# A change to a kernel

A Trainium2 kernel in raw Bass. Each change is traced through the code before it is run; then its result is given, and at the end why.

## The inputs

From the reference program:

~~~python
D_MODEL = 1024
BATCH = 1
SEQ = 256
DEPTH = 1
MEM_TOKENS = 256
EPS = 1e-6
MLA_HEADS = 8
MLA_NOPE = 64
MLA_ROPE = 32
MLA_V = 64
MLA_Q_RANK = 256
MLA_KV_RANK = 128
ROPE_BASE = 10000.0
Q_BLOCK = 128
HY_WIDTH = D_MODEL - MLA_HEADS * MLA_V
HY_ORDER = 2
HY_DIRS = 2
HY_BANDS = 16
HY_EMB = 1 + 2 * HY_BANDS
HY_FFN = 64
HY_TARGET = 1e-2
HY_FAST_PCT = 0.3
HY_SLOW_PCT = 1.5
OFF_Q = 0
OFF_KV = OFF_Q + MLA_Q_RANK
OFF_KR = OFF_KV + MLA_KV_RANK
OFF_HY = OFF_KR + MLA_ROPE
IN_COLS = OFF_HY + 3 * HY_WIDTH
MEM_HEADS = 4
MEM_HEAD_DIM = D_MODEL // MEM_HEADS
N_GROUPS = 4
EXPERTS_PER_GROUP = 8
TOP_K_IN_GROUP = 2
D_EXPERT = 256
D_MIX = D_MODEL
D_LRU = D_MIX // 2
D_ATTN = D_MIX - D_LRU
N_LRU_BLOCKS = 8
LRU_BLOCK = D_LRU // N_LRU_BLOCKS
CONV_WIDTH = 4
LRU_C = 8.0
N_HEADS = 8
HEAD_DIM = D_ATTN // N_HEADS
MOBA_BLOCK = 256
MOBA_TOPK = 3
Q_CHUNK = 32
REL_BUCKETS = 32
REL_MAX_DIST = 128
N_EXPERTS = N_GROUPS * EXPERTS_PER_GROUP
EXPERT_TOPK = 2
MOE_ROWS = 128
N_MOD = 6
def setup_inputs(seed=0):
    out = dict(first_inputs(seed))
    for name, value in second_inputs(seed + 1).items():
        if name != "x":
            out[name + "_2"] = value
    return out
def setup_inputs(seed=0):
    import zlib
    import numpy as np
    out = dict(_drawn_inputs(seed))
    spreads = {}
    factors = {'q_norm_g': 2.975,
     'hy_freq': 5.737,
     'attn_out_g': 3.166,
     'hy_out_g': 2.954,
     'cross_norm_g': 8.0,
     'mem_norm_g': 5.685,
     'ffn_norm_g': 3.702,
     'b_route_group': 7.656,
     'b_route_expert': 4.25,
     'final_norm_g': 20.798,
     'b_ada_2': 3.617,
     'conv_b_2': 8.0,
     'w_gate_a_2': 3.259,
     'b_gate_a_2': 64.0,
     'b_gate_x_2': 23.312,
     'rel_bias_2': 2.814,
     'norm_lru_g_2': 94.589,
     'norm_attn_g_2': 79.118,
     'ln1_b_2': 2.69,
     'b_router_group_2': 38.42,
     'b_router_expert_2': 60.756,
     'ln2_b_2': 2.76}
    for name, (base, spread) in spreads.items():
        noise = np.random.default_rng([zlib.crc32(name.encode()), seed]).standard_normal(out[name].shape)
        drawn = base * np.exp(spread * noise) if base else spread * noise
        out[name] = __import__('jax').numpy.asarray(drawn.astype(out[name].dtype))
    for name, factor in factors.items():
        out[name] = (out[name] * factor).astype(out[name].dtype)
    return out
~~~

## The kernel

This version passes the check below. Parts that the changes do not touch are left out, as marked.

~~~python
import itertools
from contextlib import ExitStack
import concourse.bass as bass
import numpy as np
from concourse import mybir
F32 = mybir.dt.float32
F32R = mybir.dt.float32r
I32 = mybir.dt.int32
ALU = mybir.AluOpType
ACT = mybir.ActivationFunctionType
AXX = mybir.AxisListType.X
P = 128
S = 256
D = 1024
KD = D // P
TT = S // P
# ... lines 17 to 22 left out
XH, XHD = 4, 256
G, EPG = 4, 8
NE = G * EPG
FE = 256
NPAIR = 2 * S
WIN = 64
SORTED = NPAIR + WIN
NX = NPAIR // WIN
RING = 4
SLOT = 3 * KD * FE
EPS1, EPS2 = 1e-6, 1e-5
ALPHA = float(2.0 ** 0.25)
# ... lines 35 to 60 left out
def _tables():
# ... lines 62 to 71 left out
    put("iota", np.tile(np.arange(NPAIR), (P, 1)))
# ... lines 73 to 75 left out
    tok = np.arange(TT)[None, :] * P + p[:, None]
    put("negt", -(tok / S))
    put("tmask", tok != 0)
    half = ROPE // 2
# ... lines 80 to 86 left out
    scale = (NOPE + ROPE) ** -0.5
# ... lines 88 to 118 left out
UNITS = [("filt", 2048 + 2048 + 512 + 256 + 256 + 64 + 64), ("lat", KD * LAT), ("hy0", KD * HW), ("hy1", KD * HW), ("hy2", KD * HW),
# ... lines 120 to 129 left out
FEAT = S + 2 * FFN
# ... lines 131 to 169 left out
for _s, _st in (("mk", "mk"), ("mv", "mv"), ("wo", "wo"), ("mq", "mq"), ("mo", "mo")):
# ... lines 171 to 174 left out
MIX = {(0, 0): ("wpb0", 0), (0, 1): ("wpc0", 0), (1, 0): ("wpb1", 0), (1, 1): ("wpb1", 1)}
SPLIT = ["lat", "hy0", "hy1", "hy2", "mk0", "mk1", "mv0", "mv1", "wo0", "wo1", "mq0", "mq1", "mo0", "mo1",
         "win0", "win2", "win3", "win1", "win4", "wp0", "wp1"]
CHUNKS = KD // 2
# ... lines 179 to 188 stand in the diff
    for name, w in order:
        if name == tag:
            return n + (w if t is None else t + 1)
        n += w
    raise KeyError(tag)
def two_blocks(nc, A, out):
    ctx = ExitStack()
    with ctx:
# ... lines 197 to 199 left out
        def sem(name):
            if name not in made:
                made[name] = ctx.enter_context(nc.semaphore(name))
            return made[name]
        tab = sb("tab", [P, NTAB])
        col = sb("col", [P, NCOL])
        X = sb("X", [P, TT, D])
        ROW = sb("ROW", [P, TT * D])
        st = sb("st", [P, 352])
        tabi = sb("tabi", [1, 64], I32)
# ... lines 210 to 215 left out
        with ExitStack() as again:
# ... lines 217 to 219 left out
            HTf = twice("HT", [P, KD * S])
# ... lines 221 to 224 left out
        bank = [ctx.enter_context(nc.psum_tensor(f"bank{i}", [P, 512], F32)) for i in range(8)]
# ... lines 226 to 228 left out
        HT = three(HTf[:, :], KD)
        XN = three(XNf[:, :], TT)
        def T(name, rows=P):
            return tab[0:rows, TAB_AT[name]:TAB_AT[name] + dict(TABS)[name]]
        def C(name, k=0, w=1, rows=P):
            return col[0:rows, COL_AT[name] + k:COL_AT[name] + k + w]
        ident, ones, stack = T("ident"), T("ones"), T("stack")
        used = {"st": 0, "route": 0}
        def stat(n):
            used["st"] += n
            assert used["st"] <= 352
            return st[:, used["st"] - n:used["st"]]
# ... lines 241 to 273 left out
        xsT, ysT = three(area(0, KD * SORTED), KD), three(area(KD * SORTED, KD * SORTED), KD)
        at = 2 * KD * SORTED
        spare = three(area(at, 1024), 4)
        gu_sb, gu_sum, sg = area(at, 512), area(at + 512, 256), area(at + 768, 128)
        d_sb = area(at + 1024, 1024)
        xwin = area(at + 2048, 1024).rearrange("p (i k w) -> p i k w", i=2, k=KD)
        hb = three(area(at + 3328, 128), 2)
        sel, selw = three(area(at + 3584, 1024), TT), three(area(at + 4608, 1024), TT)
        swT = three(area(at + 5632, 1024), NPAIR // P)
        ytok = three(area(0, NPAIR // P * D), NPAIR // P)
        xn_high = three(area(KD * SORTED + NPAIR, 2048), TT)
# ... lines 285 to 290 stand in the diff
            used["route"] += n
            assert route_at + used["route"] <= AR
            return area(route_at + used["route"] - n, n)
        BT = three(area(0, 3072), H1)
# ... lines 295 to 314 left out
        def got(eng, stage, j=0):
            b, use = place(stage, j)
            eng.wait_ge(sem(f"bank_full{b}"), use + 1)
            return bank[b]
        def free(last, stage, j=0):
            last.then_inc(sem(f"bank_free{place(stage, j)[0]}"), 1)
        def ready(eng, stage, j=0):
            b, use = place(stage, j)
            eng.wait_ge(sem(f"bank_free{b}"), use + 1)
        def expert_banks(b):
            base = place(f"yTa{b}", 0)[0]
            at = [bank[(base + i) % 8] for i in range(6)]
# ... lines 327 to 345 left out
        def R(ap):
            return bass.AP(rounded[ap.tensor.name], ap.offset, ap.ap)
        def part_at(name, c):
            cols = (dict(UNITS + UNITS2)[name]) // KD
# ... lines 350 to 354 left out
        def high(act, name, chunks):
            arrived(act, name)
            for c in chunks:
                if c >= 2:
                    if name in ("wp0", "wp1") and c == 3:
                        got(act, f"wpa{name[2]}", 1)
                    else:
                        act.wait_ge(sem("w_used"), 2 * SPLIT.index(name) + c - 1 - (name == "wp1"))
                w, h = part_at(name, c)
                nc.scalar.activation(R(h), w, ACT.Copy).then_inc(sem("w_high"), 1)
        def low(dve, name, chunks):
            for c in chunks:
                dve.wait_ge(sem("w_high"), chunks_to(name, c))
                w, h = part_at(name, c)
                nc.vector.tensor_tensor(R(w), w, R(h), ALU.subtract).then_inc(sem("w_low"), 1)
# ... lines 370 to 372 left out
        ssq_l, rstd_l = stat(4), stat(4)
        ssq_m, rstd_m = stat(2), stat(2)
        ssq_o, rstd_o = stat(4), stat(4)
        ssq_c, rstd_c = stat(4), stat(2)
        ssq_r, rstd_r = stat(4), stat(2)
        ssq_f, sum_f, eps_f, dev_f, dev_u, scale_f = [stat(n) for n in (4, 2, 2, 2, 2, 2)]
        nmax, rsum, rinv = three(stat(16), H1), three(stat(16), H1), three(stat(16), H1)
        xmax, xsum, xinv = three(stat(8), XH), three(stat(8), XH), three(stat(8), XH)
        amax, asum, ainv = three(stat(16), H1), three(stat(16), H1), three(stat(16), H1)
        bn_ = [[stat(12) for _ in range(TT)] for _ in range(4)]
# ... lines 383 to 391 stand in the diff
        L = three(route(72), TT)
        gmx, gex, gsum, pgrp = route(2), three(route(8), TT), route(2), route(2)
        ohg, cand4, i1g = three(route(8), TT), three(route(8), TT), route(2)
# ... lines 395 to 399 left out
        counts, starts, incl, nx, xincl, xex, cm64 = [route(32) for _ in range(7)]
        pos1, pos2 = route(2), route(2)
        pair_w = route(NPAIR // P)
        mk8, tm8, mk8b = [three(route(NX * NE), NX) for _ in range(3)]
# ... lines 404 to 407 left out
        def _(sp):
            def load(i, src, width):
                vacated(sp, i)
                sp.dma_start(ring[:, slot(i), 0:width], src).then_inc(sem(f"slot_full{slot(i)}"), 16)
            def experts(b):
                base = MOE_AT[b]
                w = W_MOE[b]
                for e in range(RING):
                    load(base + e, w[e, :, 0:GU], GU)
                    sp.dma_start(ring[:, slot(base + e), GU:SLOT], w[e, :, GU:SLOT]
                                 ).then_inc(sem(f"slot_down{e}"), 16)
                with sp.Fori(RING, NE - RING + 1, RING) as e0:
                    for r in range(RING):
                        s = slot(base + r)
                        src = w[bass.ds(e0 + r, 1)].rearrange("a p f -> p (a f)")
                        sp.wait_ge(sem(f"gu_done{b + 1}"), e0 + (r - RING + 1))
                        sp.dma_start(ring[:, s, 0:GU], src[:, 0:GU]).then_inc(sem(f"slot_full{s}"), 16)
                        sp.wait_ge(sem(f"down_done{b + 1}"), e0 + (r - RING + 1))
                        sp.dma_start(ring[:, s, GU:SLOT], src[:, GU:SLOT]).then_inc(sem(f"slot_down{r}"), 16)
                s = slot(base)
                sp.wait_ge(sem("routed"), b + 1)
                n = sp.value_load(tabi[0:1, 48:49], min_val=0, max_val=NX - 1)
                sp.wait_ge(sem(f"down_done{b + 1}"), NE - RING + 1)
                with sp.If(n > 0):
                    with sp.Fori(0, n) as j:
                        e = sp.value_load(tabi[0:1, bass.ds(40 + j, 1)], min_val=0, max_val=NE - 1)
                        sp.wait_ge(sem(f"extra_down{b + 1}"), j + 1)
                        sp.dma_start(ring[:, s, :], w[bass.ds(e, 1)].rearrange("a p f -> p (a f)")
                                     ).then_inc(sem(f"extra_w{b + 1}"), 16)
                return n
            at = dict(UNITS)["filt"] - FEAT
            for t in range(TT):
                sp.dma_start(X[:, t, :], A["x"][t * P:(t + 1) * P, :]).then_inc(sem(f"x_in{t}"), 16)
            sp.dma_start(tab[:, 0:P], A["tab"][:, 0:P]).then_inc(sem("tab"), 16)
            sp.dma_start(col[:, :], A["col"]).then_inc(sem("tab"), 16)
            sp.dma_start(ring[:, slot(0), at:at + FEAT], A["filt"][:, at:at + FEAT]).then_inc(sem("feat"), 16)
            load(PLACE["lat"], A["lat"], dict(UNITS)["lat"])
            sp.wait_ge(sem("tab"), 32)
            sp.dma_start(tab[:, P:NTAB], A["tab"][:, P:NTAB]).then_inc(sem("tab"), 16)
            sp.dma_start(ring[:, slot(0), 0:at], A["filt"][:, 0:at]).then_inc(sem(f"slot_full{slot(0)}"), 16)
            sp.dma_start(dft, A["dft"]).then_inc(sem("dft"), 16)
            for i, (name, width) in list(enumerate(UNITS))[2:]:
                load(i, A[name], width)
                if name == "hy0":
                    sp.dma_start(ROW[:, 1024:2048], bass.AP(A["hy_skip"].tensor, 0, [[0, P], [1, ORDER * HW]])
                                 ).then_inc(sem("skip"), 16)
            n = experts(0)
            for i, (name, width) in enumerate(UNITS2):
                if slot(MOE_AT[0] + NE + i) == slot(MOE_AT[0]) and i < RING:
# ... lines 457 to 463 stand in the diff
            def transposed(stage, src, n, ready_sem):
                ps = [take(pe, stage, j) for j in range(n // 2)]
                for t in range(TT):
                    pe.wait_ge(sem("normed"), upto(NORMS, ready_sem, t))
                    for k in range(n):
                        last = tr(ps[k // 2][:, (k % 2) * S + t * P:(k % 2) * S + (t + 1) * P],
                                  src[:, t, k * P:(k + 1) * P], ident)
# ... lines 471 to 482 left out
            def token_out(stage, units, x, x_low, src, banks=((0, 1), (2, 3)), between=lambda c: None):
                for name, js in zip(units, banks):
                    cols = dict(UNITS + UNITS2)[name] // KD
                    for c in range(CHUNKS):
# ... lines 487 to 492 left out
                        for t, a in sorted(itertools.product(range(TT), range(2)), key=lambda ta: ta if last_chunk else ta[::-1]):
                            k = 2 * c + a
                            tok = slice(t * P, (t + 1) * P)
# ... lines 496 to 721 left out
            def moe(b):
# ... lines 723 to 773 left out
                gu_bank, guT_bank, d_bank, dT_bank = expert_banks(b)
# ... lines 775 to 796 left out
                def step(e, r, count, first=()):
# ... lines 798 to 804 left out
                    if 0 not in first:
                        pe.wait_ge(sem(f"d_lo{b}"), e - 1)
                        pe.wait_ge(sem(f"d_hi{b}"), e - 1)
# ... lines 808 to 810 left out
                    if 1 not in first:
                        pe.wait_ge(sem(f"hb{b}"), e)
                        before = 16 * (NE // RING) * (b - 1)
                        rounds = 16 * ((e - 1) // RING + 1) if isinstance(e, int) else \
                            (e - r) * (16 // RING) + (16 if r else 0)
                        pe.wait_ge(sem(f"slot_down{(r - 1) % RING}"), rounds + before)
# ... lines 817 to 821 left out
                with pe.Fori(RING, NE - RING + 1, RING) as e0:
                    for r in range(RING):
                        c0 = 16 * ((base + r) // RING + 1)
                        step(e0 + r, r, e0 * (16 // RING) + c0)
                pe.wait_ge(sem(f"gu_sb{b}"), NE)
                gu_T().then_inc(sem(f"guT_done{b}"), 1)
                pe.wait_ge(sem(f"d_lo{b}"), NE - 1)
                pe.wait_ge(sem(f"d_hi{b}"), NE - 1)
                pe.wait_ge(sem(f"y_out{b}"), NE - 2)
                down_T().then_inc(sem(f"yT_done{b}"), 1)
# ... lines 832 to 850 stand in the diff
                        pe.wait_ge(sem(f"extra_x{b}"), j + 1)
                        pe.wait_ge(sem(f"extra_w{b}"), j * 16 + 16)
                        gate_up(xwin[:, 0], w).then_inc(sem(f"extra_gu{b}"), 1)
                        pe.wait_ge(sem(f"extra_gs{b}"), j + 1)
                        gu_T().then_inc(sem(f"extra_gT{b}"), 1)
                        pe.wait_ge(sem(f"extra_h{b}"), j + 1)
                        down(w).then_inc(sem(f"extra_down{b}"), 1)
                        pe.wait_ge(sem(f"extra_d{b}"), 2 * j + 2)
# ... lines 859 to 862 left out
                def pairs_T(stage, js):
                    for j in js:
                        pt, half = j // 2, j % 2
                        ps = take(pe, stage, j % 4)
                        for c in range(4):
                            last = tr(ps[:, c * P:(c + 1) * P], ysT[:, 4 * half + c, pt * P:(pt + 1) * P], ident)
                        full(last, stage, j % 4)
                def scatter(pt):
                    stage = (f"yTa{b}", f"yTb{b}")[pt // 2]
                    for half in range(2):
                        ready(pe, stage, 2 * (pt % 2) + half)
# ... lines 874 to 881 stand in the diff
                                full(last, f"sct{b}", 2 * t + half)
                pairs_T(f"yTa{b}", range(0, 4))
                scatter(0)
# ... lines 885 to 929 left out
            def wp_lru(u, c):
# ... lines 931 to 934 left out
                for a in range(2):
                    i = 2 * c + a
                    for t in range(TT):
                        tok = slice(t * P, (t + 1) * P)
# ... lines 939 to 944 left out
            def wp_attention(t, u, parts):
# ... lines 946 to 948 left out
                tok = slice(t * P, (t + 1) * P)
# ... lines 950 to 965 left out
                    pe.wait_ge(sem("squared"), 4)
# ... lines 967 to 980 left out
                    pe.wait_ge(sem("squared"), 7)
# ... lines 982 to 1005 left out
            pe.wait_ge(sem("squared"), 8)
# ... lines 1007 to 1012 left out
        def _(act):
            A_ = nc.scalar.activation
            steps = [0]
            def link(ins):
                steps[0] += 1
                ins.then_inc(sem("act_step"), 1)
                act.wait_ge(sem("act_step"), steps[0])
            squared = [0]
            def square(junk_, src, total):
                if squared[0]:
                    act.wait_ge(sem("squares"), squared[0])
                squared[0] += 1
                A_(junk_, src, ACT.Square, accum_out=total).then_inc(sem("squares"), 1)
            def squares(tag, src, junk_, sums, wait):
# ... lines 1027 to 1045 left out
            def hyena_conv(third):
                if third:
                    got(act, f"hyT{third - 1}", 1)
                for j in range(2):
                    ps = got(act, f"hy{third}", j)
                    for a in range(2):
                        i = 4 * third + 2 * j + a
                        A_(conv_t[:, 2 * j + a, :], ps[:, a * S:(a + 1) * S], ACT.Identity,
                           scale=C("hy_conv_w", 12 + i), bias=C("hy_conv_b", i)).then_inc(sem("mid_tap"), 1)
# ... lines 1055 to 1136 left out
            def mla_exp(h):
                ps = got(act, f"sc{h}")
                act.wait_ge(sem("neg_max"), h + 1)
                for t in range(TT):
                    last = A_(prob[:, h % 2, t, :], ps[:, t * S:(t + 1) * S], ACT.Exp, bias=nmax[:, h, t:t + 1],
                              accum_out=rsum[:, h, t:t + 1])
# ... lines 1143 to 1178 left out
            def half_squares(stage, u, t, sums):
                ready(act, stage, 2 * u + t)
                cols = slice(u * 512, (u + 1) * 512)
# ... lines 1182 to 1186 left out
                    act.wait_ge(sem("squares"), squared[0])
                    A_(dev[:, t:t + 1], sums[:, 2 + t:3 + t], ACT.Sqrt, scale=1.0 / D, bias=eps[:, t:t + 1]
                       ).then_inc(sem("dev"), 1)
# ... lines 1190 to 1211 left out
            for h in range(XH):
# ... lines 1213 to 1216 left out
                for t in range(TT):
                    last = A_(prob[:, h % 2, t, :], ps[:, t * S:(t + 1) * S], ACT.Exp, bias=xmax[:, h, t:t + 1],
                              scale=float(XHD ** -0.5), accum_out=xsum[:, h, t:t + 1])
# ... lines 1220 to 1242 left out
            def moe(b):
# ... lines 1244 to 1269 left out
                for j in range(2):
                    ps = got(act, f"swT{b}", j)
                    for a in range(2):
                        last = A_(spare[:, 2 * j + a, :], ps[:, a * S:(a + 1) * S], ACT.Copy,
                                  accum_out=pair_w[:, 2 * j + a:2 * j + a + 1])
# ... lines 1275 to 1277 left out
                gu_bank, guT_bank, d_bank, dT_bank = expert_banks(b)
                def silu(e):
                    act.wait_ge(sem(f"gsum{b}"), e + 1)
                    A_(sg, gu_sum[:, 0:2 * WIN], ACT.Silu).then_inc(sem(f"silu{b}"), 1)
                def evac_gu(e, first=False):
                    act.wait_ge(sem(f"gu_done{b}"), e + 1)
                    if not first:
                        act.wait_ge(sem(f"guT_done{b}"), e)
                    A_(gu_sb, gu_bank[:, :], ACT.Copy).then_inc(sem(f"gu_sb{b}"), 1)
                def evac_down(e, first=False):
                    act.wait_ge(sem(f"down_done{b}"), e + 1)
                    if not first:
                        act.wait_ge(sem(f"yT_done{b}"), e)
                    A_(d_sb[:, 0:512], d_bank[0][:, :], ACT.Copy).then_inc(sem(f"d_lo{b}"), 1)
                for e in range(RING):
# ... lines 1293 to 1307 stand in the diff
                    with act.Fori(0, n) as j:
                        act.wait_ge(sem(f"extra_gu{b}"), j + 1)
# ... lines 1310 to 1319 stand in the diff
                       scale=pair_w[:, j // 2:j // 2 + 1]).then_inc(sem("x_high"), 1)
            moe(1)
            def deviation(t):
                act.wait_ge(sem("moments"), t + 1)
                ready(act, "sct1", 2 * t + 1)
                A_(dev_u[:, t:t + 1], mv_[0][:, t, 1:2], ACT.Sqrt, bias=eps_f[:, t:t + 1]).then_inc(sem("dev"), 1)
# ... lines 1326 to 1334 left out
            A_(dev_f, eps_f, ACT.Sqrt, scale=float(1 / (EPS2 * ALPHA ** 2))).then_inc(sem("dev"), 1)
# ... lines 1336 to 1352 left out
            for j in range(2):
                ps = got(act, "xl", j)
                for a in range(2):
                    i = 2 * j + a
                    A_(xc[:, i, :], ps[:, a * S:(a + 1) * S], ACT.Identity, scale=C("conv_w_2", 12 + i),
                       bias=C("conv_b_2", i)).then_inc(sem("last_tap"), 1)
# ... lines 1359 to 1379 left out
            A_(th[:, :, :], th[:, :, :], ACT.Sqrt).then_inc(sem("mult"), 1)
# ... lines 1381 to 1387 left out
            def a_exp(h):
# ... lines 1389 to 1391 left out
                A_(prob2[:, h % 2, 0:P], score[:, 0:P], ACT.Exp, bias=amax[:, h, 0:1],
                   accum_out=asum[:, h, 0:1]).then_inc(sem("a_prob"), 1)
                A_(prob2[:, h % 2, P:P + S], score[:, P:P + S], ACT.Exp, bias=amax[:, h, 1:2],
                   accum_out=asum[:, h, 1:2]).then_inc(sem("a_prob"), 1)
# ... lines 1396 to 1399 left out
                A_(th[:, i, :], ps[:, 0:S], ACT.Square).then_inc(sem("squared"), 1)
# ... lines 1401 to 1406 left out
                A_(sq[:, i, :], hh[:, i, :], ACT.Square).then_inc(sem("squared"), 1)
# ... lines 1408 to 1428 left out
            A_(dev_a, eps_a, ACT.Sqrt).then_inc(sem("dev"), 1)
            def deviation_of(i, t):
                act.wait_ge(sem("moments"), MOMENTS.index((i, t)) + 1)
                A_(dev_n[i][:, t:t + 1], mv_[i][:, t, 1:2], ACT.Sqrt, bias=eps_2).then_inc(sem("dev"), 1)
            junk2 = area(14336, 1024)
            def statistics(i, t):
                link(A_(junk2, X[:, t, :], ACT.Copy, accum_out=sum_z[i, t]))
                A_(mean_z[i, t], sum_z[i, t], ACT.Copy, scale=-1.0 / D).then_inc(sem("mean"), 1)
                act.wait_ge(sem("mean"), MEANS.index((i, t)) + 1)
                link(A_(junk2, X[:, t, :], ACT.Square, bias=mean_z[i, t], accum_out=ssq_z[i, t]))
                A_(dev_n[i][:, t:t + 1], ssq_z[i, t], ACT.Sqrt, scale=1.0 / D, bias=eps_2).then_inc(sem("dev"), 1)
# ... lines 1440 to 1442 left out
                statistics(1, t)
            act.wait_ge(sem("x_mid"), 1)
            statistics(2, 0)
# ... lines 1446 to 1451 stand in the diff
            steps = [0]
            def link(ins):
                steps[0] += 1
                ins.then_inc(sem("dve_step"), 1)
                dve.wait_ge(sem("dve_step"), steps[0])
# ... lines 1457 to 1460 left out
            def normalised(tag, src, dst, rstd, done):
                dve.wait_ge(sem("roots"), upto(ROOTS, tag))
# ... lines 1463 to 1465 left out
            def moments_of(i, t):
                link(V.bn_stats(bn_[i][t][:, 0:6], X[:, t, 0:512]))
                link(V.bn_stats(bn_[i][t][:, 6:12], X[:, t, 512:1024]))
                V.bn_aggr(mv_[i][:, t, :], bn_[i][t][:, :].rearrange("p (a b) -> p a b", a=2)).then_inc(sem("moments"), 1)
            def moments(i):
# ... lines 1471 to 1600 left out
            dve.wait_ge(sem("roots"), upto(ROOTS, "lkv"))
# ... lines 1602 to 1685 left out
                        dve.wait_ge(sem("squares"), upto(SQUARES, tag, 1))
# ... lines 1687 to 1694 left out
                    dve.wait_ge(sem("dev"), DEVS.index((tag, t)) + 1)
# ... lines 1696 to 1740 left out
            def moe(b):
# ... lines 1742 to 1797 left out
                iota = T("iota")
# ... lines 1799 to 1813 left out
                if b == 2:
                    V.tensor_tensor(diag2, ident.unsqueeze(1).broadcast_to([P, KD, P]),
                                    mod[:, 40:48].unsqueeze(2).broadcast_to([P, KD, P]), ALU.mult).then_inc(sem("diag2"), 1)
                for k in range(1, KD, 2):
# ... lines 1818 to 1820 left out
                    else:
                        last = V.tensor_scalar(xsT[:, k, 0:NPAIR], ps[:, :], gain(k), shift(k), ALU.mult, ALU.add)
                    free(last, f"gx{b}", k)
                for j in range(2):
                    ps = got(dve, f"swT{b}", j)
                    x_highs[0] += 1
                    dve.wait_ge(sem("x_high"), x_highs[0])
                    sw = slice(2 * j, 2 * j + 2)
                    free(V.tensor_scalar(R(swT[:, sw, :]), three(ps[:, :], 2), 0.0, None, ALU.is_gt), f"swT{b}", j)
                V.memset(xsT[:, :, NPAIR:SORTED], 0.0).then_inc(sem("pad"), 1)
                link(V.tensor_copy(tabi[0:1, 0:NE], starts[0:1, :]))
# ... lines 1832 to 1837 stand in the diff
                    return s
                def x_window(e, i, first=False):
                    s = window(e, i)
                    if not first:
                        dve.wait_ge(sem(f"gu_done{b}"), e - 1)
                    V.tensor_copy(xwin[:, i], xsT[:, :, bass.ds(s, WIN)]).then_inc(sem(f"xwin{b}"), 1)
# ... lines 1844 to 1849 left out
                gu_bank, guT_bank, d_bank, dT_bank = expert_banks(b)
# ... lines 1851 to 1857 left out
                def hidden(e, first=False):
# ... lines 1859 to 1862 left out
                        dve.wait_ge(sem(f"down_done{b}"), e)
                    V.tensor_tensor(hb.rearrange("p a b -> p (a b)"), sg, gu_sum[:, 2 * WIN:4 * WIN], ALU.mult
                                    ).then_inc(sem(f"hb{b}"), 1)
                def evac_down(e, first=False):
# ... lines 1867 to 1895 stand in the diff
                    V.tensor_copy(tabi[0:1, 40:48], xid[r, :]).then_inc(sem(f"extra_y{b}"), 1)
# ... lines 1897 to 1906 stand in the diff
                        evac_down(e - 1, e == 1)
                def experts(first, end):
                    with dve.Fori(first, end - RING + 1, RING) as e0:
                        for q in range(RING):
                            hidden(e0 + (q - 1))
# ... lines 1912 to 1939 stand in the diff
                    stage = (f"yTa{b}", f"yTb{b}")[j // 4]
                    ps = got(dve, stage, j % 4)
                    x_highs[0] += 1
                    dve.wait_ge(sem("x_high"), x_highs[0])
                    cols = slice((j % 2) * 512, (j % 2 + 1) * 512)
                    free(V.scalar_tensor_tensor(out=R(ytok_low[:, j // 2, cols]), in0=ps[:, :],
                                                scalar=pair_w[:, j // 2:j // 2 + 1], in1=R(ytok[:, j // 2, cols]),
                                                op0=ALU.mult, op1=ALU.subtract), stage, j % 4)
            moe(1)
            def gained(j):
                ps = got(dve, "sct1", j)
                if j % 2 == 0:
                    dve.wait_ge(sem("squares"), upto(SQUARES, "f", j))
                cols = slice((j % 2) * 512, (j % 2 + 1) * 512)
                V.tensor_tensor(X[:, j // 2, cols], ps[:, :], ROW[:, cols], ALU.mult).then_inc(sem("f_gain"), 1)
            def gained_moments(t):
                dve.wait_ge(sem("f_gain"), 2 * t + 2)
                moments_of(0, t)
                dve.wait_ge(sem("squares"), upto(SQUARES, "f", 2 * t + 1))
# ... lines 1959 to 1963 left out
            def block2_start(t):
                dve.wait_ge(sem("dev"), DEVS.index((0, t)) + 1)
# ... lines 1966 to 1968 left out
            dve.wait_ge(sem("rows"), 16)
# ... lines 1970 to 1990 left out
            dve.wait_ge(sem("dev"), DEVS.index("f") + 1)
# ... lines 1992 to 2027 left out
            dve.wait_ge(sem("mult"), 1)
# ... lines 2029 to 2065 left out
            def wp_lru(u, ts):
                cols = slice(u * 512, (u + 1) * 512)
# ... lines 2068 to 2076 left out
            def wp_attention(t):
                for u in range(2):
                    cols = slice(u * 512, (u + 1) * 512)
# ... lines 2080 to 2116 left out
                    dve.wait_ge(sem("roots"), upto(ROOTS, "lru"))
# ... lines 2118 to 2132 left out
            dve.wait_ge(sem("dev"), DEVS.index("a") + 1)
            link(V.reciprocal(rstd_a[:, 0:2], dev_a))
            def root(i, t):
                dve.wait_ge(sem("dev"), DEVS.index((i, t)) + 1)
                link(V.reciprocal(rstd_n[i][:, t:t + 1], dev_n[i][:, t:t + 1]))
            def mid_norm(t):
                dve.wait_ge(sem("rows"), 48)
                dve.wait_ge(sem("mean"), MEANS.index((1, t)) + 1)
# ... lines 2141 to 2143 left out
                V.scalar_tensor_tensor(out=X[:, t, :], in0=XN[:, t, :], scalar=rstd_n[1][:, t:t + 1],
                                       in1=ROW[:, 1024:2048], op0=ALU.mult, op1=ALU.add).then_inc(sem("x_mid"), 1)
# ... lines 2146 to 2150 left out
            moments_of(2, 1)
            root(2, 0)
            V.tensor_scalar(XN[:, 0, :], X[:, 0, :], mean_z[2, 0], rstd_n[2][:, 0:1], ALU.add, ALU.mult).then_inc(sem("normed"), 1)
            root(2, 1)
            dve.wait_ge(sem("moments"), MOMENTS.index((2, 1)) + 1)
# ... lines 2156 to 2189 stand in the diff
            steps = [0]
            def link(ins):
                steps[0] += 1
                ins.then_inc(sem("pool_step"), 1)
                pool.wait_ge(sem("pool_step"), steps[0])
            order = []
            def rooted(tag):
                order.append(tag)
                assert tuple(order) == tuple(n for n, _ in ROOTS[:len(order)])
                pool.wait_ge(sem("roots"), len(order))
            def root(waits, sums, out_, width, eps, done):
                for s in waits:
                    pool.wait_ge(sem("squares"), upto(SQUARES, s))
                link(G_.tensor_scalar(out_, sums, 1.0 / width, eps, ALU.mult, ALU.add))
                G_.tensor_tensor(out_, out_, half_neg[:, 0:out_.shape[1]], ALU.pow).then_inc(sem("roots"), 1)
                rooted(done)
            def broadcast_row(dst, name, n, done):
                a = A[name]
                pool.dma_start(dst, bass.AP(a.tensor, 0, [[0, P], [1, n]])).then_inc(sem(done), 16)
            link(G_.memset(half_neg, -0.5))
            link(G_.memset(eps_2, EPS2))
            G_.memset(h2[64:65, :], 1.0).then_inc(sem("h2_one"), 1)
            pool.wait_ge(sem("h2_one"), 1)
            for n, m in enumerate((krb[:, :, :], cm[:, :, :], zero32)):
                G_.memset(m, 0.0).then_inc(sem("zeros"), 1)
# ... lines 2215 to 2224 left out
            for n in range(ORDER):
# ... lines 2226 to 2231 left out
                for t in range(TT):
                    G_.tensor_tensor(skip_z[:, t, :], Z[:, t, :], skip[:, n, :], ALU.mult).then_inc(sem("skip_z"), 1)
# ... lines 2234 to 2243 left out
            G_.memset(relb[BUCKETS:BUCKETS + 1, :], NEG).then_inc(sem("mask_row"), 1)
            pool.wait_ge(sem("mask_row"), 1)
            pool.wait_ge(sem("moments"), TT)
            pool.dma_start(ROW[:, 0:1024], A["gates_w"]).then_inc(sem("gates_w"), 16)
            for j in range(2):
                got(pool, "gx", j)
            broadcast_row(ROW[:, 0:1024], "ln1_g_2", D, "rows")
# ... lines 2251 to 2269 stand in the diff
def _padded(w, rows=P):
    out = np.zeros((rows,) + w.shape[1:], w.dtype)
    out[:w.shape[0]] = w
    return out
# ... lines 2274 to 2281 left out
def _arrays(i):
# ... lines 2283 to 2287 left out
    cols = []
# ... lines 2289 to 2303 left out
    half = ROPE // 2
# ... lines 2305 to 2340 left out
~~~

## The check

Each version is built for the chip and then run in the instruction-level simulator with its race detector on. The run must end, and the outputs must be finite and agree with the reference within bounds. A version can fail by a data race, a semaphore race, a deadlock, NaN or inf, wrong values, a read of memory that it has not written, or a refusal by the build. The simulator fills memory that was never written with NaN and refuses most reads of bytes that still belong to an earlier tile.

## Change 1, to the kernel above

~~~diff
--- before.py
+++ after.py
@@ -179,10 +179,10 @@
 PARTS = [(_s, _c) for _s in SPLIT[:-3] for _c in range(CHUNKS)] \
     + [(_s, _c) for _s, _c0 in (("win4", 0), ("wp0", 0), ("win4", 2), ("wp1", 0), ("wp0", 2), ("wp1", 2)) for _c in (_c0, _c0 + 1)]
 SQUARES = [("x", 2), ("l", 4), ("m", 2), ("ao", 2), ("z", 2), ("c", 4), ("r", 4), ("f", 4)]
-ROOTS = [(_t, 1) for _t in ("x", "lq", "lkv", "m", "ao", "z", "lru", "ln3")]
-MOMENTS = [(0, 0), (0, 1), (2, 1), (3, 0), (3, 1)]
-DEVS = [("c", 0), ("c", 1), ("r", 0), ("r", 1), (0, 0), (0, 1), "f", "a", (1, 0), (1, 1), (2, 0), (2, 1)]
-MEANS = [(1, 0), (1, 1), (2, 0)]
+ROOTS = [(_t, 1) for _t in ("x", "lq", "lkv", "m", "ao", "z", "lru")]
+MOMENTS = [(0, 0), (0, 1), (2, 1), (3, 0)]
+DEVS = [("c", 0), ("c", 1), ("r", 0), ("r", 1), (0, 0), (0, 1), "f", "a", (1, 0), (1, 1), (2, 0), (2, 1), (3, 0), (3, 1)]
+MEANS = [(1, 0), (1, 1), (2, 0), (3, 1)]
 NORMS = [(_t, 2) for _t in ("xn_x", "xn_m", "ao_n", "z_n", "xn_c", "xn_r1", "xn_u", "xn_r2")]
 def upto(order, tag, t=None):
     n = 0
@@ -285,6 +285,7 @@
         xn_low = three(area(KD * SORTED + NPAIR + 2048, 2048), TT)
         ytok_low = three(area(at + 1536, NPAIR // P * D), NPAIR // P)
         diag2, g2row = three(HTf[:, 0:1024], KD), HTf[:, 1024:2048]
+        alpha = HTf[:, 0:P]
         oneh, relb, brow = HTf[:, 0:512], HTf[:, 512:512 + H1], HTf[:, 1024:1536]
         route_at = at + 6656
         def route(n):
@@ -383,9 +384,9 @@
         mv_ = [three(stat(4), TT) for _ in range(4)]
         rstd_n = [stat(2) for _ in range(4)]
         ssq_a, rstd_a, dev_a, eps_a, eps_2, idle = [stat(n) for n in (4, 4, 2, 2, 1, 1)]
-        dev_n = [None, stat(2), stat(2)]
+        dev_n = [None, stat(2), stat(2), stat(2)]
         eps_c, dev_c, eps_r, dev_r = [bn_[1][q // 2][:, 4 + 2 * (q % 2):6 + 2 * (q % 2)] for q in range(4)]
-        sum_z, mean_z, ssq_z = [{at: bn_[at[0]][at[1]][:, q:q + 1] for at in MEANS} for q in range(3)]
+        sum_z, mean_z, ssq_z = [{at: bn_[at[0]][at[1]][:, q:q + 1] for at in MEANS} for q in (9, 10, 11)]
         sp_l, sp8 = stat(28), stat(4)
         sp8n = stat(4)
         half_neg = stat(4)
@@ -457,7 +458,12 @@
                     sp.wait_ge(sem("extra_down1"), n + 1)
                 load(MOE_AT[0] + NE + i, A[name], width)
             experts(1)
-            sp.wait_ge(sem("stored"), 16 * TT)
+            for t in range(TT):
+                for u in range(2):
+                    sp.wait_ge(sem("x_end"), 2 * t + u + 1)
+                    sp.dma_start(out[t * P:(t + 1) * P, u * 512:(u + 1) * 512], X[:, t, u * 512:(u + 1) * 512]
+                                 ).then_inc(sem("stored"), 16)
+            sp.wait_ge(sem("stored"), 32 * TT)
         @block.tensor
         def _(pe):
             mm, tr = nc.tensor.matmul, nc.tensor.transpose
@@ -832,19 +838,21 @@
                 pe.wait_ge(sem(f"hb{b}"), NE)
                 pe.wait_ge(sem(f"slot_down{RING - 1}"), 16 * (NE // RING) * b)
                 down(ring[:, slot(base + NE - 1), :]).then_inc(sem(f"down_done{b}"), 1)
+                pe.wait_ge(sem("routed"), b)
                 acc = {}
                 def start_sum(js):
                     for j in js:
                         acc[j] = take(pe, f"sct{b}", j)
-                        if b == 1:
-                            mm(acc[j][:, :], ident, X[:, j // 2, (j % 2) * 512:(j % 2 + 1) * 512], start=True, stop=False)
+                        mm(acc[j][:, :], ident if b == 1 else alpha, X[:, j // 2, (j % 2) * 512:(j % 2 + 1) * 512],
+                           start=True, stop=False)
+                if b == 2:
+                    pe.wait_ge(sem("diag2"), 2)
                 start_sum((2, 3))
+                n = pe.value_load(tabi[0:1, 48:49], min_val=0, max_val=NX - 1)
                 pe.wait_ge(sem(f"d_lo{b}"), NE)
                 pe.wait_ge(sem(f"d_hi{b}"), NE)
                 pe.wait_ge(sem(f"y_out{b}"), NE - 1)
                 down_T().then_inc(sem(f"yT_done{b}"), 1)
-                pe.wait_ge(sem("routed"), b)
-                n = pe.value_load(tabi[0:1, 48:49], min_val=0, max_val=NX - 1)
                 with pe.If(n > 0):
                     with pe.Fori(0, n) as j:
                         w = ring[:, slot(base), :]
@@ -874,8 +882,7 @@
                     for t in range(TT):
                         for half in range(2):
                             tok, cols = slice(t * P, (t + 1) * P), slice(half * 512, (half + 1) * 512)
-                            mm(acc[2 * t + half][:, :], R(swT[:, pt, tok]), R(ytok[:, pt, cols]), start=b == 2 and pt == 0,
-                               stop=False)
+                            mm(acc[2 * t + half][:, :], R(swT[:, pt, tok]), R(ytok[:, pt, cols]), start=False, stop=False)
                             last = mm(acc[2 * t + half][:, :], R(swT[:, pt, tok]), R(ytok_low[:, pt, cols]),
                                       start=False, stop=pt == NPAIR // P - 1)
                             if pt == NPAIR // P - 1:
@@ -1293,15 +1300,17 @@
                     if e >= 1:
                         silu(e - 1)
                     evac_gu(e, e == 0)
-                    if e >= 1:
+                    if e >= 1 and b == 1:
                         evac_down(e - 1, e == 1)
                 with act.Fori(RING, NE - RING + 1, RING) as e0:
                     for r in range(RING):
                         silu(e0 + (r - 1))
                         evac_gu(e0 + r)
-                        evac_down(e0 + (r - 1))
+                        if b == 1:
+                            evac_down(e0 + (r - 1))
                 silu(NE - 1)
-                evac_down(NE - 1)
+                if b == 1:
+                    evac_down(NE - 1)
                 act.wait_ge(sem("routed"), b)
                 n = act.value_load(tabi[0:1, 48:49], min_val=0, max_val=NX - 1)
                 with act.If(n > 0):
@@ -1310,10 +1319,10 @@
                         A_(gu_sb, gu_bank[:, :], ACT.Copy).then_inc(sem(f"extra_gs{b}"), 1)
                         act.wait_ge(sem(f"extra_sum{b}"), j + 1)
                         A_(sg, gu_sum[:, 0:2 * WIN], ACT.Silu).then_inc(sem(f"extra_s{b}"), 1)
-                        act.wait_ge(sem(f"extra_down{b}"), j + 2)
-                        A_(d_sb[:, 0:512], d_bank[0][:, :], ACT.Copy).then_inc(sem(f"extra_d{b}"), 1)
-                if b == 1:
-                    link(A_(dev_f, ones[:, 0:TT], ACT.Sqrt))
+                        if b == 1:
+                            act.wait_ge(sem(f"extra_down{b}"), j + 2)
+                            A_(d_sb[:, 0:512], d_bank[0][:, :], ACT.Copy).then_inc(sem(f"extra_d{b}"), 1)
+                link(A_(idle, eps_2, ACT.Sqrt))
                 for j in range(8):
                     ps = got(act, (f"yTa{b}", f"yTb{b}")[j // 4], j % 4)
                     A_(R(ytok[:, j // 2, (j % 2) * 512:(j % 2 + 1) * 512]), ps[:, :], ACT.Copy,
@@ -1446,6 +1455,22 @@
             deviation_of(2, 1)
             link(A_(idle, eps_2, ACT.Exp))
             moe(2)
+            deviation_of(3, 0)
+            z = bn_[3][1]
+            for u in range(2):
+                ps = got(act, "sct2", 2 + u)
+                A_(ysT[:, u, 0:512], ps[:, :], ACT.Copy, accum_out=z[:, u:u + 1]).then_inc(sem("squares"), 1)
+            act.wait_ge(sem("squares"), squared[0] + 2)
+            link(A_(z[:, 2:3], z[:, 0:1], ACT.Copy, scale=-1.0 / D))
+            A_(mean_z[3, 1], z[:, 1:2], ACT.Identity, scale=-1.0 / D, bias=z[:, 2:3]).then_inc(sem("mean"), 1)
+            act.wait_ge(sem("mean"), MEANS.index((3, 1)) + 1)
+            for u in range(2):
+                ps = got(act, "sct2", 2 + u)
+                A_(ysT[:, 2 + u, 0:512], ps[:, :], ACT.Square, bias=mean_z[3, 1], accum_out=z[:, 3 + u:4 + u]
+                   ).then_inc(sem("squares"), 1)
+                act.wait_ge(sem("squares"), squared[0] + 3 + u)
+            link(A_(z[:, 5:6], z[:, 3:4], ACT.Identity, scale=1.0 / D, bias=eps_2))
+            A_(dev_n[3][:, 1:2], z[:, 4:5], ACT.Sqrt, scale=1.0 / D, bias=z[:, 5:6]).then_inc(sem("dev"), 1)
         @block.vector
         def _(dve):
             V = nc.vector
@@ -1832,6 +1857,11 @@
                 dve.wait_ge(sem("pad"), b)
                 for k in range(0, KD):
                     ready(dve, f"gx{b}", k)
+                if b == 2:
+                    for j in range(2):
+                        got(dve, "g2r", j)
+                        ready(dve, "g2r", j)
+                    V.tensor_scalar(alpha, ident, ALPHA, None, ALU.mult).then_inc(sem("diag2"), 1)
                 def window(e, i, table=0):
                     s = dve.value_load(tabi[0:1, bass.ds(table + e, 1)] if not isinstance(e, int)
                                        else tabi[0:1, table + e:table + e + 1], min_val=0, max_val=NPAIR)
@@ -1867,29 +1897,38 @@
                     dve.wait_ge(sem(f"down_done{b}"), e + 1)
                     if not first:
                         dve.wait_ge(sem(f"yT_done{b}"), e)
-                    V.tensor_copy(d_sb[:, 512:1024], d_bank[1][:, :]).then_inc(sem(f"d_hi{b}"), 1)
-                def extra_windows():
-                    r = slice(0, 1)
-                    c1, s1, x1, xi1, xe1 = counts[r, :], starts[r, :], nx[r, :], xincl[r, :], xex[r, :]
+                    if b == 2:
+                        V.tensor_tensor(d_sb[:, 0:512], d_bank[0][:, :], g2row[:, 0:512], ALU.mult).then_inc(sem(f"d_lo{b}"), 1)
+                    evac_high().then_inc(sem(f"d_hi{b}"), 1)
+                def evac_high():
+                    if b == 2:
+                        return V.tensor_tensor(d_sb[:, 512:1024], d_bank[1][:, :], g2row[:, 512:1024], ALU.mult)
+                    return V.tensor_copy(d_sb[:, 512:1024], d_bank[1][:, :])
+                r = slice(0, 1)
+                c1, s1, x1, xi1, xe1 = counts[r, :], starts[r, :], nx[r, :], xincl[r, :], xex[r, :]
+                mk, tm, mb = mk8[r], tm8[r], mk8b[r]
+                slots = T("iota")[r, 0:NX].unsqueeze(2).broadcast_to([1, NX, NE])
+                def each(v):
+                    return v.unsqueeze(1).broadcast_to([1, NX, NE])
+                def extra_counts():
                     link(V.tensor_scalar(x1, c1, float(WIN), None, ALU.is_gt))
                     for k in range(2, S // WIN):
                         link(V.scalar_tensor_tensor(out=x1, in0=c1, scalar=float(k * WIN), in1=x1, op0=ALU.is_gt, op1=ALU.add))
                     link(V.tensor_tensor_scan(xi1, x1, zero32[r, :], 0.0, ALU.add, ALU.add))
                     link(V.tensor_tensor(xe1, xi1, x1, ALU.subtract))
                     link(V.tensor_scalar(cm64[r, :], c1, float(WIN), None, ALU.subtract))
-                    slots = T("iota")[r, 0:NX].unsqueeze(2).broadcast_to([1, NX, NE])
-                    def each(v):
-                        return v.unsqueeze(1).broadcast_to([1, NX, NE])
-                    mk, tm, mb = mk8[r], tm8[r], mk8b[r]
+                def extra_slots():
                     link(V.tensor_tensor(mk, slots, each(xe1), ALU.is_ge))
                     link(V.tensor_tensor(mb, slots, each(xi1), ALU.is_lt))
                     link(V.tensor_tensor(mk, mk, mb, ALU.mult))
                     link(V.tensor_tensor(tm, slots, each(xe1), ALU.subtract))
                     link(V.tensor_scalar(tm, tm, 1.0, float(WIN), ALU.add, ALU.mult))
+                def extra_starts():
                     link(V.tensor_tensor(tm, tm, each(cm64[r, :]), ALU.min))
                     link(V.tensor_tensor(tm, tm, each(s1), ALU.add))
                     link(V.tensor_tensor(tm, tm, mk, ALU.mult))
                     link(V.reduce_sum(xst[r, :], tm, AXX))
+                def extra_experts():
                     link(V.tensor_tensor(mk, mk, each(T("eid")[r, :]), ALU.mult))
                     link(V.reduce_sum(xid[r, :], mk, AXX))
                     V.tensor_copy(tabi[0:1, 32:40], xst[r, :]).then_inc(sem(f"extra_down{b}"), 1)
@@ -1897,10 +1936,18 @@
                     V.tensor_copy(tabi[0:1, 48:49], xi1[:, NE - 1:NE]).then_inc(sem("routed"), 1)
                 x_window(0, 0, True)
                 x_window(1, 1, True)
-                for e in range(RING):
+                for e in range(2 * RING):
                     if e >= 1:
                         hidden(e - 1, e == 1)
                         x_window(e + 1, (e + 1) % 2)
+                    if e == RING:
+                        extra_counts()
+                    elif e == RING + 1:
+                        extra_slots()
+                    elif e == RING + 2:
+                        extra_starts()
+                    elif e == RING + 3:
+                        extra_experts()
                     if e >= 2:
                         y_window(e - 2, e == 2)
                     if e >= 1:
@@ -1912,28 +1959,36 @@
                             x_window(e0 + (q + 1), (q + 1) % 2)
                             y_window(e0 + (q - 2))
                             evac_down(e0 + (q - 1))
-                experts(RING, NE // 2)
-                extra_windows()
-                experts(NE // 2, NE)
+                def extra_x(j):
+                    s = dve.value_load(tabi[0:1, bass.ds(32 + j, 1)], min_val=0, max_val=NPAIR)
+                    V.tensor_copy(xwin[:, 0], xsT[:, :, bass.ds(s, WIN)]).then_inc(sem(f"extra_x{b}"), 1)
+                experts(2 * RING, NE)
                 hidden(NE - 1)
+                dve.wait_ge(sem("routed"), b)
+                n = dve.value_load(tabi[0:1, 48:49], min_val=0, max_val=NX - 1)
+                dve.wait_ge(sem(f"gu_done{b}"), NE - 1)
+                dve.wait_ge(sem(f"xwin{b}"), NE + 1)
+                extra_x(0)
                 y_window(NE - 2)
                 evac_down(NE - 1)
                 y_window(NE - 1)
                 dve.wait_ge(sem(f"y_out{b}"), NE)
-                dve.wait_ge(sem(f"xwin{b}"), NE + 1)
-                n = dve.value_load(tabi[0:1, 48:49], min_val=0, max_val=NX - 1)
                 with dve.If(n > 0):
                     with dve.Fori(0, n) as j:
                         s = dve.value_load(tabi[0:1, bass.ds(32 + j, 1)], min_val=0, max_val=NPAIR)
-                        dve.wait_ge(sem(f"extra_down{b}"), j + 1)
-                        V.tensor_copy(xwin[:, 0], xsT[:, :, bass.ds(s, WIN)]).then_inc(sem(f"extra_x{b}"), 1)
                         dve.wait_ge(sem(f"extra_gT{b}"), j + 1)
                         gate_sum().then_inc(sem(f"extra_sum{b}"), 1)
                         dve.wait_ge(sem(f"extra_s{b}"), j + 1)
+                        dve.wait_ge(sem(f"extra_down{b}"), j + 1)
                         V.tensor_tensor(hb.rearrange("p a b -> p (a b)"), sg, gu_sum[:, 2 * WIN:4 * WIN],
                                         ALU.mult).then_inc(sem(f"extra_h{b}"), 1)
+                        dve.wait_ge(sem(f"extra_x{b}"), j + 1)
+                        extra_x(j + 1)
                         dve.wait_ge(sem(f"extra_down{b}"), j + 2)
-                        V.tensor_copy(d_sb[:, 512:1024], d_bank[1][:, :]).then_inc(sem(f"extra_d{b}"), 1)
+                        if b == 2:
+                            V.tensor_tensor(d_sb[:, 0:512], d_bank[0][:, :], g2row[:, 0:512], ALU.mult
+                                            ).then_inc(sem(f"extra_d{b}"), 1)
+                        evac_high().then_inc(sem(f"extra_d{b}"), 1)
                         dve.wait_ge(sem(f"extra_yT{b}"), j + 1)
                         y_add(s).then_inc(sem(f"extra_y{b}"), 1)
                 for j in range(8):
@@ -2156,34 +2211,28 @@
             V.tensor_scalar(XN[:, 1, :], X[:, 1, :], mv_[2][:, 1, 0:1], rstd_n[2][:, 1:2],
                             ALU.subtract, ALU.mult).then_inc(sem("normed"), 1)
             norm_done("xn_r2")
-            def full_layer_norm(i, rows, done, before=lambda t: None):
-                for t in range(TT):
-                    before(t)
-                    moments_of(i, t)
-                    dve.wait_ge(sem("rows"), rows)
-                    dve.wait_ge(sem("moments"), MOMENTS.index((i, t)) + 1)
-                    link(V.scalar_tensor_tensor(out=X[:, t, :], in0=X[:, t, :], scalar=mv_[i][:, t, 0:1],
-                                                in1=ROW[:, 0:1024], op0=ALU.subtract, op1=ALU.mult))
-                dve.wait_ge(sem("roots"), upto(ROOTS, f"ln{i}"))
-                for t in range(TT):
-                    V.scalar_tensor_tensor(out=X[:, t, :], in0=X[:, t, :], scalar=rstd_n[i][:, t:t + 1],
-                                           in1=ROW[:, 1024:2048], op0=ALU.mult, op1=ALU.add).then_inc(sem(done), 1)
-                for t in range(TT):
-                    dve.wait_ge(sem(done), t + 1)
             moe(2)
-            got(dve, "g2r", 1)
-            mixf = diag2.rearrange("p a b -> p (a b)")[:, 0:512]
-            for j in range(2):
-                ready(dve, "g2r", j)
-            def moe_residual(t):
+            dve.wait_ge(sem("rows"), 80)
+            def last_norm(t, mean, sub):
                 for u in range(2):
-                    j = 2 * t + u
-                    ps = got(dve, "sct2", j)
-                    free(V.tensor_tensor(mixf, ps[:, :], g2row[:, u * 512:(u + 1) * 512], ALU.mult), "sct2", j)
-                    ready(dve, "sct2", j)
-                    x = X[:, t, u * 512:(u + 1) * 512]
-                    link(V.scalar_tensor_tensor(out=x, in0=x, scalar=ALPHA, in1=mixf, op0=ALU.mult, op1=ALU.add))
-            full_layer_norm(3, 80, "x_end", moe_residual)
+                    ps = got(dve, "sct2", 2 * t + u)
+                    cols = slice(u * 512, (u + 1) * 512)
+                    link(V.scalar_tensor_tensor(out=X[:, t, cols], in0=ps[:, :], scalar=mean,
+                                                in1=ROW[:, cols], op0=sub, op1=ALU.mult))
+                root(3, t)
+                for u in range(2):
+                    cols = slice(u * 512, (u + 1) * 512)
+                    V.scalar_tensor_tensor(out=X[:, t, cols], in0=X[:, t, cols], scalar=rstd_n[3][:, t:t + 1],
+                                           in1=ROW[:, 1024 + u * 512:1536 + u * 512], op0=ALU.mult, op1=ALU.add
+                                           ).then_inc(sem("x_end"), 1)
+            for u in range(2):
+                ps = got(dve, "sct2", u)
+                link(V.bn_stats(bn_[3][0][:, 6 * u:6 * u + 6], ps[:, :]))
+            V.bn_aggr(mv_[3][:, 0, :], bn_[3][0][:, :].rearrange("p (a b) -> p a b", a=2)).then_inc(sem("moments"), 1)
+            dve.wait_ge(sem("moments"), MOMENTS.index((3, 0)) + 1)
+            last_norm(0, mv_[3][:, 0, 0:1], ALU.subtract)
+            dve.wait_ge(sem("mean"), MEANS.index((3, 1)) + 1)
+            last_norm(1, mean_z[3, 1], ALU.add)
         @block.gpsimd
         def _(pool):
             G_ = nc.gpsimd
@@ -2251,19 +2300,9 @@
             broadcast_row(ROW[:, 1024:2048], "ln1_b_2", D, "rows")
             ready(pool, "lss")
             root([], ssq_a[:, 2:4], rstd_a[:, 2:4], HW, EPS2, "lru")
-            def ln_root(i):
-                pool.wait_ge(sem("moments"), MOMENTS.index((i, TT - 1)) + 1)
-                link(G_.tensor_scalar(rstd_n[i], mv_[i][:, :, 1], EPS2, 1.0, ALU.add, ALU.mult))
-                G_.tensor_tensor(rstd_n[i], rstd_n[i], half_neg[:, 0:2], ALU.pow).then_inc(sem("roots"), 1)
-                rooted(f"ln{i}")
             pool.wait_ge(sem("x_mid"), TT)
             broadcast_row(ROW[:, 0:1024], "ln2_g_2", D, "rows")
             broadcast_row(ROW[:, 1024:2048], "ln2_b_2", D, "rows")
-            ln_root(3)
-            for t in range(TT):
-                pool.wait_ge(sem("x_end"), t + 1)
-                pool.dma_start(out[t * P:(t + 1) * P, :], X[:, t, :]).then_inc(sem("stored"), 16)
-            pool.wait_ge(sem("stored"), 16 * TT)
 def _ktiles(w):
     k, n = w.shape
     return np.ascontiguousarray(w.reshape(k // P, P, n).transpose(1, 0, 2).reshape(P, -1))
~~~

### Trace

1. The hunks, in order.
- Tables: `ROOTS` loses `ln3`, `MOMENTS` loses (3,1), `DEVS` gains (3,0) and (3,1), `MEANS` gains (3,1).
- `alpha = HTf[:, 0:P]`, over `diag2`.
- `dev_n[3]` takes 2 columns of `st`; `sum_z`, `mean_z`, `ssq_z` move to columns 9, 10, 11 of `bn_`.
- SP: four stores, on `x_end` and `stored`.
- PE: `routed` wait moved up, seed matmul also for b = 2, `diag2` wait at 2.
- PE `scatter`: `start=False` always.
- ACT: `evac_down` only for b = 1.
- ACT extras: `extra_d` only for b = 1; `link(A_(idle, eps_2, ACT.Sqrt))`.
- ACT tail: reads `sct2` banks 2 and 3; touches `squares`, `mean`, `dev`.
- DVE: writes `alpha`, increments `diag2`.
- DVE: both `d_sb` halves for b = 2; `extra_windows` cut in four.
- DVE: unrolled loop of 8.
- DVE: `extra_x` prefetch into `xwin[:, 0]`.
- DVE: `last_norm` reads `sct2` directly.
- Pool: `ln_root` and the stores removed.

2. Space in `st`. The printed `stat` calls give 46 + 48 + 24 + 48 + 96 + 16 + 8 + 14 + 6 + 32 + 4 + 4 = 346 against 352. Lines 370 to 372 are left out; on the printed calls the assert holds.

3. Columns of `bn_`. The tail uses `z[:, 0:6]` of `bn_[3][1]`, and `mean_z[3, 1]` is column 10. In `bn_[1]`, `eps_c`, `dev_c`, `eps_r`, `dev_r` sit in columns 4 to 7, clear of 9 to 11. `moments_of(2, 1)` fills `bn_[2][1]`, whereas `MEANS` uses `bn_[2][0]`. No overlap.

4. Does `alpha` overwrite `diag2` under a reader? The write follows `got(dve, "g2r", j)` and `ready(dve, "g2r", j)` for both j, the same stage the old code waited on before it reused `diag2` as `mixf` and read `g2row`. PE reads `alpha` after `pe.wait_ge(sem("diag2"), 2)`, and only two printed increments exist. The place of the `g2r` matmuls and their evacuation is left out, so whether the earlier waits can block is not decided by printed lines.

5. Accumulation in `sct{b}`. `start_sum` now opens each bank with `start=True` over 512 columns. The Trainium skill, PSUM — Partial Sum Buffer, states that such a matmul clears the written-bits of its bank and sets them for the columns it writes, so the `start=False` matmuls add. The call for banks 0 and 1 is left out; `scatter` indexes `acc[2 * t + half]` for all four. The sum is ALPHA·X plus the scattered rows, now scaled by `g2row` at `d_sb`, which is linear in the column.

6. DVE loop cover. e = 0..7 gives `hidden` 0..6, `x_window` 2..8, `y_window` 0..5, `evac_down` 0..6. `Fori(8, 29, 4)` starts with `hidden(7)`, `x_window(9)`, `y_window(6)`, `evac_down(7)`. At e0 = 16, q = 0 these are 15, 17, 14, 15. The last, e0 = 28, q = 3, gives 30, 32, 29, 30, and the tail does the rest. `xwin{b}` ends at 33, equal to `NE + 1`. For b = 2, `d_lo` rises once per `evac_down`, 32 in all, which meets `pe.wait_ge(sem(f"d_lo{b}"), NE)`.

7. `extra_x(0)` against readers of `xwin[:, 0]`. The last even expert is 30, and `gu_done >= 31` covers it. The last writer, `x_window(32, 0)`, is covered by `xwin >= 33`. `routed` is incremented at e = 7, long before any moved wait on it.

8. Extra loop. `extra_x(j + 1)` follows the wait `extra_gT >= j + 1`, which lies behind `extra_gs` and so behind `extra_gu`; `gate_up` of trip j has finished reading. With n at most 7, j = 6 loads `tabi[39]`, inside the written range 32:40. `hb` is rewritten after `extra_down >= j + 1`. `extra_d` gets two increments a trip, from ACT and DVE for b = 1 and both from DVE for b = 2, matching `2 * j + 2`. The d banks have DVE as sole reader for b = 2.

9. `link(A_(idle, eps_2, ACT.Sqrt))` in `moe(1)`. Pool writes `eps_2` under `link` before any `roots` increment, and DVE waits on `roots` ahead of the work that feeds the experts. The dropped write of `dev_f` was a placeholder; `A_(dev_f, eps_f, ACT.Sqrt, ...)` writes it before the wait on `DEVS.index("f") + 1`.

10. Tail counts. `SQUARES` totals 26, so the new waits are 28, 29, 30. `moments` reaches 4 at `bn_aggr`, which releases `deviation_of(3, 0)` and `dev` = 13, the value `root(3, 0)` needs. `mean` reaches 4, `dev` 14. `x_end` runs 1 to 4, SP waits 1 to 4, and `stored` reaches 4 × 16 = 64 = `32 * TT`. The removed `ln3` leaves no printed waiter. The junk writes to `ysT[:, 0:4, 0:512]` follow `got(act, "sct2", ...)`, which lies behind the transposes that read `ysT`. No cycle among these waits.

11. Who reads which `sct2` bank, and when? First phase: DVE runs `bn_stats` and `last_norm(0, ...)` on banks 0 and 1, ACT runs its two `Copy` reads on banks 2 and 3. These are disjoint. ACT then increments `mean` to 4 and at once starts `A_(ysT[:, 2 + u, 0:512], ps[:, :], ACT.Square, bias=mean_z[3, 1], ...)` on bank 2, then on bank 3.

12. DVE passes `dve.wait_ge(sem("mean"), MEANS.index((3, 1)) + 1)` on that same value 4 and enters `last_norm(1, ...)`. Its waits before reading are `got(dve, "sct2", 2)` and `got(dve, "sct2", 3)`, which only ask `bank_full`, already met. It reads `in0=ps[:, :]` from banks 2 and 3, all 128 partitions. Does anything tie these reads to the `Square` reads? The wait on `dev` = 14 is in `root(3, t)`, which comes after both reads. `dev` = 13 was raised before ACT's first `Copy`. DVE has no wait on `squares` at 29 or 30, and ACT waits on nothing from DVE after `moments` = 4. The two engines' reads of each bank are unordered.

13. Is a read beside a read a fault? The Trainium skill, PSUM — Partial Sum Buffer, states that two engines on one bank and quadrant collide, a ScalarE read with a VectorE read included, and that the readers can get wrong data. Elsewhere the kernel separates such pairs: at `swT` and `yTa`, DVE waits on `x_high` before it reads a bank that ACT reads. The new tail has no such line.

14. Weighing. The missing order on `sct2` banks 2 and 3 does not depend on data or on n: no semaphore connects the pair on any schedule. Steps 2 to 10 closed on printed lines, except the early `g2r` waits of step 4, which would stall sooner only if unseen PE code placed that stage late; nothing printed shows that. The forecast is that the run reaches the tail and fails there on a PSUM bank conflict between ACT's `Square` and DVE's `scalar_tensor_tensor` in `last_norm(1, ...)`.

Verdict before the run: it fails with a data race (chance of passing: 10 in 100).

### Result

The version failed with a data race.

~~~text
PsumBankConflict: PSUM bank conflict (core 0): DVE READ(bank7) and the earlier Activation READ(bank7) both use PSUM bank 7, partitions 0-31, and nothing orders them: the earlier instruction is Activation instruction #582 and engine DVE is only synchronized with Activation instructions through #581.
Prior Instruction I-5116 : ACT Activation wait:S[bank_full7]>=31 out=[dt.float32@arena_set+5760:[[17408, 128], [1, 512]], dt.float32@st_set+257:[[352, 128], [1, 1]]] in=[dt.float32@bank7_set:[[512, 128], [1, 512]], dt.float32@st_set+264:[[352, 128], [1, 1]], 1, 0] func=ActivationFunctionType.Square  update:S[squares]++1
Current Instruction I-8017 : DVE TensorScalarPtr wait:S[bank_full7]>=31 out=[dt.float32@X_set+1024:[[2048, 128], [1, 512]]] in=[dt.float32@bank7_set:[[512, 128], [1, 512]], dt.float32@st_set+264:[[352, 128], [1, 1]], dt.float32@ROW_set:[[2048, 128], [1, 512]]] op0=AluOpType.add reverse0=False op1=AluOpType.mult reverse1=False apply_transpose=False is_tensor_scalar_addr=False is_scalar_tensor_tensor=True is_tensor_tensor_scan=False negate_second_output=False  update:S[dve_step]++1
~~~

## Trying a fix

Steps 11 and 12 found it: bank7 is `sct2` stage 2, I-5116 (Activation #582) is the first `Square`, I-8017 is the first read in `last_norm(1, ...)`, and #581 is the `mean` increment. A repair can hold DVE until both `Square` reads have completed; `dev` at 14 shows that.

~~~diff
--- before.py
+++ after.py
@@ -2233,4 +2233,5 @@
             last_norm(0, mv_[3][:, 0, 0:1], ALU.subtract)
             dve.wait_ge(sem("mean"), MEANS.index((3, 1)) + 1)
+            dve.wait_ge(sem("dev"), DEVS.index((3, 1)) + 1)
             last_norm(1, mean_z[3, 1], ALU.add)
         @block.gpsimd
~~~

ACT raises `dev` to 14 only after its own waits on `squares` for both `Square` instructions, so DVE reads either bank after ACT has finished with it. `root(3, 1)` already asks for 14, and ACT waits on nothing from DVE in between, so no new count or cycle arises. Banks of stages 0 and 1 have DVE as their only reader. What remains is a fault after this point or on a left-out line. Chance of passing: 85 in 100.

The patched version passed the check.

The run confirms that waiting for `dev` at 14 closes the fault and reveals no second one (the patched version was not run on a chip). It cures both banks. DVE gives up the overlap of its first pass for t = 1 with ACT's `Square` reads, and also waits for the `Identity` and the `Sqrt` after them. That #581 is the `mean` increment is likely, not shown: the message names no semaphore for it.

## Why change 1 failed

The rule comes from the Trainium skill, PSUM — Partial Sum Buffer: two engines may not use one bank and quadrant at once, read against read included. Before the change, DVE alone read the `sct2` banks for b = 2, in `moe_residual`, so its own order was enough.

By that page the fault also shows on a chip when the reads overlap: a collision error and mostly wrong read data (not run on a chip).

The trace in hindsight. Step 12 decided it, with the rule in step 13.

Step 10 is false: "`SQUARES` totals 26, so the new waits are 28, 29, 30". The sum 2+4+2+2+2+4+4+4 is 24, giving 26, 27, 28 if `squared[0]` stands at that total. Step 12 inherits this: "at 29 or 30" is 27 or 28. The waits use `squared[0]`, so the finding stands.

Step 2 rested on left-out lines: the message puts `bn_[3][1]` at 254, the printed calls at 250, so the total is at least 350 of 352. Steps 4, 5 and the `swT` remark of step 13 also rested on left-out lines. Step 14 is therefore too strong where it says that steps 2 to 10 closed on printed lines except for the `g2r` waits. The failing run reached the tail, so the `g2r` waits did not block, and the patched version passed with those lines unchanged.

To carry over. When a change splits the use of PSUM between two engines, list the banks and quadrants each instruction reads or writes. Where both use the same one, look for a semaphore raised after one engine's access and waited on before the other's. A shared wait on the bank being full, or on a statistic raised before that last read, does not separate the two readers.
